# A change to a kernel

A Trainium2 kernel in Tile for eight cores. Each change is traced through the code before it is run; then its result is given, and at the end why.

## The inputs

From the reference program:

~~~python
D_MODEL = 1024
BATCH = 1
SEQ = 512
DEPTH = 2
GRID_W = 64
CTX_LEN = 256
N_DIFF_HEADS = 6
DIFF_HEAD_DIM = 64
DIFF_V_DIM = 2 * DIFF_HEAD_DIM
N_FOURIER_GROUPS = 4
FOURIER_GROUP_DIM = 64
ATTN_QK_W = N_DIFF_HEADS * 2 * DIFF_HEAD_DIM
ATTN_V_W = N_DIFF_HEADS * DIFF_V_DIM
FOURIER_W = N_FOURIER_GROUPS * FOURIER_GROUP_DIM
EVEN_IN_W = 2 * ATTN_QK_W + ATTN_V_W + FOURIER_W
EVEN_MIX_W = ATTN_V_W + FOURIER_W
CONV_K = 3
N_EXPERTS = 16
EC_CAPACITY_FACTOR = 2
D_EXPERT = 1024
ROPE_BASE = 10000.0
Q_BLOCK = 128
EPS = 1e-6
N_EVEN = (DEPTH + 1) // 2
N_ODD = DEPTH // 2
kernel_name = 'hybrid_diffattn_fourier_shortconv_ecmoe_dit'
_drawn_inputs = setup_float32
def setup_float32(seed: int = 0) -> dict:
    key = jax.random.key(0)
    ks = jax.random.split(key, 24)
    def nrm(k, shape, s):
        return jax.random.normal(k, shape, jnp.float32) * s
    D = D_MODEL
    return {
        'x': nrm(ks[0], (BATCH, SEQ, D), 1.0),
        'c': nrm(ks[1], (BATCH, D), 1.0),
        'ctx': nrm(ks[2], (BATCH, CTX_LEN, D), 1.0),
        'c_ctx': nrm(ks[3], (D,), 1.0),
        'ada_w': nrm(ks[4], (DEPTH, D, 6 * D), 0.5 * D ** -0.5),
        'ada_b': nrm(ks[5], (DEPTH, 6 * D), 0.02),
        'norm_mix': 1.0 + nrm(ks[6], (DEPTH, D), 0.02),
        'norm_ffn': 1.0 + nrm(ks[7], (DEPTH, D), 0.02),
        'attn_w_in': nrm(ks[8], (N_EVEN, D, EVEN_IN_W), D ** -0.5),
        'attn_q_norm': 1.0 + nrm(ks[9], (N_EVEN, DIFF_HEAD_DIM), 0.02),
        'attn_k_norm': 1.0 + nrm(ks[10], (N_EVEN, DIFF_HEAD_DIM), 0.02),
        'lam_q1': nrm(ks[11], (N_EVEN, DIFF_HEAD_DIM), 0.1),
        'lam_k1': nrm(ks[12], (N_EVEN, DIFF_HEAD_DIM), 0.1),
        'lam_q2': nrm(ks[13], (N_EVEN, DIFF_HEAD_DIM), 0.1),
        'lam_k2': nrm(ks[14], (N_EVEN, DIFF_HEAD_DIM), 0.1),
        'attn_subln': 1.0 + nrm(ks[15], (N_EVEN, DIFF_V_DIM), 0.02),
        'attn_w_out': nrm(ks[16], (N_EVEN, EVEN_MIX_W, D), EVEN_MIX_W ** -0.5),
        'conv_w_in': nrm(ks[17], (N_ODD, D, 3 * D), D ** -0.5),
        'conv_w': nrm(ks[18], (N_ODD, CONV_K, D), CONV_K ** -0.5),
        'conv_w_out': nrm(ks[19], (N_ODD, D, D), D ** -0.5),
        'router_w': nrm(ks[20], (DEPTH, D, N_EXPERTS), D ** -0.5),
        'moe_w_gate': nrm(ks[21], (DEPTH, N_EXPERTS, D, D_EXPERT), D ** -0.5),
        'moe_w_up': nrm(ks[22], (DEPTH, N_EXPERTS, D, D_EXPERT), D ** -0.5),
        'moe_w_down': nrm(ks[23], (DEPTH, N_EXPERTS, D_EXPERT, D), D_EXPERT ** -0.5),
    }
def setup_float32(seed=0):
    import zlib
    import numpy as np
    out = dict(_drawn_inputs(seed))
    spreads = {}
    factors = {'norm_mix': 4.19,
     'norm_ffn': 6.275,
     'attn_q_norm': 8.0,
     'attn_k_norm': 8.0,
     'lam_k1': 6.627,
     'lam_q2': 7.221,
     'lam_k2': 8.0,
     'attn_subln': 8.0}
    for name, (base, spread) in spreads.items():
        noise = np.random.default_rng([zlib.crc32(name.encode()), seed]).standard_normal(out[name].shape)
        drawn = base * np.exp(spread * noise) if base else spread * noise
        out[name] = __import__('jax').numpy.asarray(drawn.astype(out[name].dtype))
    for name, factor in factors.items():
        out[name] = (out[name] * factor).astype(out[name].dtype)
    return out
def setup_inputs():
    return {k: jnp.asarray(v).astype(jnp.bfloat16) for k, v in setup_float32(0).items()}
~~~

## The kernel

This version passes the check below. Parts that the changes do not touch are left out, as marked.

~~~python
import numpy as np
from concourse import mybir
import concourse.bass as bass
F = mybir.dt
ACT = mybir.ActivationFunctionType
ALU = mybir.AluOpType
AX = mybir.AxisListType
GROUPS = [list(range(8))]
EPS = 1e-6
def input_shard_spec():
    a = ("core_a", "core_b", "hbm")
    return {
        "moe_w_gate": (None, a, None, None),
        "moe_w_up": (None, a, None, None),
        "moe_w_down": (None, a, None, None),
        "ada_w": (None, None, a),
        "ada_b": (None, a),
        "conv_w": (None, None, a),
# ... lines 19 to 25 stand in the diff
    f = inv[d % 16]
    isrow = (d < 32).astype(np.float32)
    sign = np.where((p % 32) < 16, -1.0, 1.0).astype(np.float32)
    r8 = np.arange(8, dtype=np.float32)
    c64 = np.arange(64, dtype=np.float32)
    cr = np.cos(f[:, None] * r8) * isrow[:, None]
    cc = np.cos(f[:, None] * c64) * (1 - isrow)[:, None]
    sr = np.sin(f[:, None] * r8) * (isrow * sign)[:, None]
    sc = np.sin(f[:, None] * c64) * ((1 - isrow) * sign)[:, None]
# ... lines 35 to 41 stand in the diff
    dft = dft.reshape(4, 128, 1024).transpose(1, 0, 2)
    k = np.arange(64)
    a64 = 2 * np.pi * ((k[:, None] * k[None, :]) % 64) / 64
    t64 = np.zeros((8, 64, 64), np.float16)
    for r in range(8):
        j = (r % 2) * 32 + np.arange(32)
        t64[r, :, :32] = np.cos(a64[:, j])
        t64[r, :, 32:] = -np.sin(a64[:, j])
    tok = 4 * p[:, None] + np.arange(4)[None, :]
    oth = (4 * np.arange(128)[None, :] + np.arange(4)[:, None]).reshape(-1)
    import ml_dtypes
    tb = np.where(oth[None, None, :] < tok[:, :, None], -1e-37, 0.0).astype(ml_dtypes.bfloat16)
    return c32, np.ascontiguousarray(dft), t64, tb
def kernel(tc, ins, outs):
# ... lines 56 to 63 left out
    V, S, P, T, Q = nc.vector, nc.scalar, nc.gpsimd, nc.tensor, nc.sync
    pid = nc.partition_id()
    es = contextlib.ExitStack()
    with es:
        cp = es.enter_context(tc.sbuf_pool(name="cp", bufs=1))
        wp = es.enter_context(tc.sbuf_pool(name="wp", bufs=1))
        ps = es.enter_context(tc.psum_pool(name="ps", bufs=1))
        def big(shape, dt, name):
            return ps.tile(shape, dt, name=name, tag="big", bufs=3)
        last = {}
        def chained(q, inst):
            prev = last.get(q)
            if prev is not None:
                tc.add_manual_dep(inst.ins, prev, mybir.DependencyInfo(mybir.DependencyClass.NoSync, mybir.DependencyReason.DATA))
            last[q] = inst.ins.name
            return inst
        def ld(out, in_):
            return chained("q", Q.dma_start(out=out, in_=in_))
        def sml(shape, dt, name):
            return ps.tile(shape, dt, name=name, tag="sml", bufs=2)
        def exchange(jobs, shared):
            with tc.collective(replica_groups=GROUPS, shared_outs=[s[:] for s in shared], sems=len(jobs)) as cc:
                for sem, (o, i, kw, acq) in zip(cc.sems, jobs):
                    inc = cc.remote_dma_broadcast_einops(o, i, remote_sem=sem, **kw)
                    cc.wait_inc(sem, inc, acquire=[acq])
        def col(ap, shape):
            return ap.unsqueeze(2).to_broadcast(shape)
        c32 = cp.tile([128, NC32], F.float32, name="c32")
        rows = cp.tile([32, 128], F.bfloat16, name="rows")
        rows2 = cp.tile([32, 128], F.bfloat16, name="rows2")
        ident_b = cp.tile([128, 128], F.bfloat16, name="ident_b")
        ident_h = cp.tile([128, 128], F.float16, name="ident_h")
        adaw = cp.tile([128, 8, 768], F.bfloat16, name="adaw", tag="adaw")
        adab = cp.tile([1, 2, 768], F.bfloat16, name="adab")
        asrc = ins["ada_w"][0].rearrange("(k p) f -> p k f", p=128)
        ld(rows[0:8], ins["c"][0].rearrange("(k p) -> k p", p=128))
        chained("act0", S.dma_start(out=rows[8:16], in_=ins["c_ctx"][:].rearrange("(k p) -> k p", p=128)))
        for n in range(4):
            ld(adaw[:, 2 * n:2 * n + 2], asrc[:, 2 * n:2 * n + 2])
        chained("act0", S.dma_start(out=rows[16:32], in_=ins["norm_mix"][:].rearrange("l (k p) -> (l k) p", p=128)))
        chained("act0", S.dma_start(out=adab[:], in_=ins["ada_b"][:].unsqueeze(0)))
        S.preload_act_table_set("natural_log_exp_and_others")
        at = tc.sbuf_pool(name="attn", bufs=1)
        A = at.__enter__()
# ... lines 108 to 121 stand in the diff
        mskn, msks = c32[0:4, o0 + 210:o0 + 211], c32[0:4, o0 + 211:o0 + 212]
        V.memset(rows2[:], 0.0)
# ... lines 124 to 140 stand in the diff
        T.transpose(prm_ps[:, 0:32], rows[:], ident_b[0:32, 0:32])
        prm = cp.tile([128, 64], F.float32, name="prm")
        cvec, nmix, nffn = prm[:, 0:16], prm[:, 16:32], prm[:, 32:48]
        gq, gk, subl = prm[:, 48:49], prm[:, 49:50], prm[:, 50:51]
        cw = prm[:, 51:54]
        V.tensor_copy(prm[:, 0:32], prm_ps[:, 0:32])
        sl = cp.tile([128, 16], F.float32, name="sl")
        S.activation(sl[:], cvec, ACT.Exp, scale=-1.0)
# ... lines 149 to 159 left out
        def ada(l, wt, nv):
            ad = sml([128, 6, 2 * nv], F.float32, "ad")
            for k in range(8):
                for j in range(6):
                    T.matmul(ad[:, j], lhsT=wt[:, k, j * 128:(j + 1) * 128], rhs=cv[:, 0:2 * nv, k], start=(k == 0 and j == 0), stop=False, skip_group_check=True)
            for j in range(6):
                T.matmul(ad[:, j], lhsT=adab[0:1, l, j * 128:(j + 1) * 128], rhs=bsel[:, 0:2 * nv], start=False, stop=True, skip_group_check=True)
            adl = cp.tile([128, 6, nv], F.float32, name=f"adl{l}")
            V.tensor_reduce(adl[:], ad[:].rearrange("p j (v h) -> p j v h", h=2), op=ALU.add, axis=AX.X)
            al = cp.tile([128, 8, 6, nv], F.float32, name=f"adall{l}")
            exchange([(al[:], adl[:], dict(repeat="R p j v -> S p R j v"), al[:])], [al])
# ... lines 171 to 183 stand in the diff
        ld_win(2)
        ld(wf[:], wsrc[:, :, bass.ds((pid // 2) * 64 + 2304, 64)])
        ld(t64[:], t64_d[bass.ds(pid, 1)].rearrange("a p f -> (a p) f"))
        ld(rows2[18:19], ins["attn_subln"][:])
        ld(rows2[19:22], ins["conv_w"][0])
        for n, nm in enumerate(["lam_q1", "lam_q2", "lam_k1", "lam_k2"]):
            ld(lamv[:, n], ins[nm][:])
        ld(xo[:], ins["x"][0, bass.ds(pid * 64, 64), :])
        dft = cp.tile([128, 4, 1024], F.float16, name="dft", tag="adaw")
        ld(dft[:], dft_d[:])
        wts = {}
        WN = ("moe_w_gate", "moe_w_up", "moe_w_down")
        def load_moe(l, j, nm, qs, pool, gate_src=None):
            if qs[0] == 0:
                wts[l, nm, j] = pool.tile([128, 8, 1024], F.bfloat16, name=f"w{nm}{l}{j}", tag=f"{nm}{j}", bufs=1)
            w = wts[l, nm, j]
            src = ins[nm][l, j].rearrange("(k p) f -> p k f", p=128)
            if gate_src is not None:
                V.tensor_copy(w[0:1, 2 * qs[0], 0:1], gate_src)
            for q in qs:
                ld(w[:, 2 * q:2 * q + 2], src[:, 2 * q:2 * q + 2])
        load_moe(0, 0, WN[0], range(4), wp)
        load_moe(0, 0, WN[1], range(4), wp)
        wo = cp.tile([128, 8, 1024], F.bfloat16, name="wo", tag="wo")
        ld(wo[:, 0:6], ins["attn_w_out"][0, 0:768].rearrange("(k p) f -> p k f", p=128))
        ld(wo[:, 6:8], ins["attn_w_out"][0, 768:1024].rearrange("(p u) f -> p u f", u=2))
        wrt = cp.tile([128, 2, 8, 16], F.bfloat16, name="wrt")
        ld(wrt[:], ins["router_w"][:].rearrange("l (k p) e -> p l k e", p=128))
        load_moe(0, 1, WN[0], range(4), wp)
        load_moe(0, 1, WN[1], range(4), wp)
# ... lines 214 to 219 stand in the diff
        junk = A.tile([128, 1024], F.bfloat16, name="junk", tag="junk")
        xT = cp.tile([128, 8, 768], F.bfloat16, name="xT", tag="T2")
# ... lines 222 to 389 stand in the diff
        V.tensor_reduce(ls[:], lm[:], op=ALU.add, axis=AX.X)
        S.activation(ls[:], ls[:], ACT.Exp)
        V.tensor_sub(ls[:, 0:1], ls[:, 1:2], ls[:, 0:1])
        V.tensor_scalar_add(ls[:, 0:1], ls[:, 0:1], -0.2)
        lps = sml([128, 1], F.float32, "lps")
        T.matmul(lps[:], lhsT=onesr[:], rhs=ls[:, 0:1], start=True, stop=True)
        neglam = cp.tile([128, 1], F.float32, name="neglam")
        V.tensor_copy(neglam[:], lps[:])
        subl8 = cp.tile([128, 1], F.float32, name="subl8")
        V.tensor_scalar(subl8[:], subl, 0.8, None, op0=ALU.mult)
        oT = cp.tile([128, 512], F.float16, name="oT")
        yF = cp.tile([32, 512], F.float16, name="yF")
        t2_ = A.tile([128, 8, 768], F.float16, name="t2_", tag="T1")
# ... lines 403 to 407 left out
        def pe_scores(*tiles):
            for im in tiles:
                sps[im] = big([128, 1024], F.float32, "sp")
            for o, n in ((0, 512), (512, 256)):
                for x, (qi, ki) in enumerate(((0, 0), (1, 0), (0, 1))):
                    for i, m in tiles:
                        r = slice(m * 64, (m + 1) * 64)
                        chained("pe", T.matmul(sps[i, m][:, o:o + n], lhsT=qhl[r, qi, i * 128:(i + 1) * 128], rhs=khl[r, ki, o:o + n], start=(x == 0), stop=(x == 2)))
        def dve_max(i, m):
            if m == 0:
                sms[i, "nb"] = A.tile([128, 2], F.float32, name="nb", tag="nb", bufs=2)
                sms[i, "sm"] = A.tile([128, 2], F.float32, name="sm", tag="sm", bufs=2)
            nb = sms[i, "nb"]
            chained("dve", V.reduce_max(nb[:, m:m + 1], sps[i, m][:, 0:768], axis=AX.X))
            chained("dve", V.tensor_scalar(nb[:, m:m + 1], nb[:, m:m + 1], nrq[:, i, m:m + 1], None, op0=ALU.mult))
        def act_exp(i, m):
            chained("act", S.activation(a2v[(2 * i + m) % 4], sps[i, m][:, 0:768], ACT.Exp, scale=rq[:, i, m:m + 1],
                                        bias=sms[i, "nb"][:, m:m + 1], accum_out=sms[i, "sm"][:, m:m + 1]))
        def dve_dg(i):
            sm = sms[i, "sm"]
            chained("dve", V.reciprocal(sm[:], sm[:]))
            for m in range(2):
                d0 = (2 * i + m) % 4 * 128
                dgs[i, m] = t2_[:, 6, d0:d0 + 128]
                if m == 0:
                    chained("dve", V.tensor_scalar(dgs[i, m], ident_h[:], sm[:, 0:1], None, op0=ALU.mult))
                else:
                    chained("dve", V.tensor_scalar(dgs[i, m], ident_h[:], sm[:, 1:2], neglam[:], op0=ALU.mult, op1=ALU.mult))
        def pe_probs(i):
            for h in range(2):
                aps = apss[i, h] = sml([128, 3, 128], F.float32, "aps")
# ... lines 439 to 443 left out
        def act_cp(i):
            chained("act", S.copy(aTv(i)[:, 0:3], apss[i, 0][:]))
        def dve_cp(i):
            chained("dve", V.tensor_copy(aTv(i)[:, 3:6], apss[i, 1][:]))
        def pe_pv(i):
            home = sps[i + 2, 1] if i < 2 else big([128, 1024], F.float32, "oo")
            oos[i] = home[:, 768:1024].rearrange("p (a q) -> p a q", a=2)
            for kt in range(6):
                chained("pe", T.matmul(oos[i][:, 0], lhsT=v16[:, kt], rhs=aTv(i)[:, kt], start=(kt == 0), stop=(kt == 5)))
        def act_sq(i):
            osq = orrs[i, "q"] = A.tile([128, 128], F.float16, name="osq", tag="osq", bufs=2)
            chained("act", S.activation(osq[:], oos[i][:, 0], ACT.Square, scale=0.125))
        def pe_ss(i):
            chained("pe", T.matmul(oos[i][:, 1], lhsT=ones_h[:], rhs=orrs[i, "q"][:], start=True, stop=True))
        def act_rs(i):
            orr = orrs[i] = A.tile([128, 128], F.float32, name="orr", tag="orr", bufs=2)
            chained("act", S.activation(orr[:], oos[i][:, 1], ACT.Ln, scale=64.0 / 128, bias=epsc[:]))
            chained("act", S.activation(orr[:], orr[:], ACT.Exp, scale=-0.5))
        def dve_o(i):
            chained("dve", V.scalar_tensor_tensor(oT[:, i * 128:(i + 1) * 128], oos[i][:, 0], subl8[:], orrs[i][:], op0=ALU.mult, op1=ALU.mult))
        def fourier():
            fps = big([32, 512], F.float32, "fps")
            for i in range(4):
                for h in range(2):
                    chained("pe", T.matmul(fps[:], lhsT=z16[:, i, h * 32:(h + 1) * 32], rhs=dft[:, i, h * 512:(h + 1) * 512], start=(i == 0 and h == 0), stop=(i == 3 and h == 1)))
            chained("act", S.mul(yF[:], fps[:], float(1.0 / np.sqrt(512.0 * 64.0))))
        pe_scores((0, 0), (0, 1))
        pe_scores((1, 0))
# ... lines 472 to 479 stand in the diff
        for i in range(4):
            if i < 3:
                act_exp(i + 1, 0)
            dve_dg(i)
            if i < 2:
                pe_scores((i + 2, 0))
# ... lines 486 to 494 left out
                dve_max(i + 2, 0)
            act_cp(i)
            dve_cp(i)
            if i > 0:
                dve_o(i - 1)
            if i == 3:
# ... lines 501 to 506 stand in the diff
        tb = cp.tile([128, 4, 512], F.bfloat16, name="tb")
        ld(tb[:], tb_d[:])
        adaw1 = cp.tile([128, 8, 768], F.bfloat16, name="adaw1", tag="T2")
        asrc1 = ins["ada_w"][1].rearrange("(k p) f -> p k f", p=128)
        for n in range(2):
            ld(adaw1[:, 4 * n:4 * n + 4], asrc1[:, 4 * n:4 * n + 4])
        wc = cp.tile([128, 8, 384], F.bfloat16, name="wc", tag="T3")
        csrc = ins["conv_w_in"][0].rearrange("(k p) f -> p k f", p=128)
        for n in range(3):
            ld(wc[:, :, n * 128:(n + 1) * 128], csrc[:, :, bass.ds(pid * 128 + n * 1024, 128)])
        xoT = cp.tile([128, 8, 64], F.float32, name="xoT")
        tp = sml([128, 8, 64], F.bfloat16, "tpo")
        for k in range(8):
            T.transpose(tp[:, k], xo[:, k * 128:(k + 1) * 128], ident_b[0:64, 0:64])
        S.copy(xoT[:], tp[:])
        wr32 = cp.tile([128, 2, 8, 16], F.float32, name="wr32")
        V.tensor_copy(wr32[:], wrt[:])
        def router_prep(l, ad, nm):
            af = affine(ad, l, 3, 0, "af" + nm, nffn)
            aw = cp.tile([128, 8, 16], F.float32, name="aw" + nm)
            V.tensor_mul(aw[:], wr32[:, l], col(af[:], [128, 8, 16]))
            sp = sml([64, 16], F.float32, "shr")
            for m in range(8):
                T.matmul(sp[:], lhsT=chunk(ad, 3)[:, m:m + 1].to_broadcast([128, 64]), rhs=wr32[:, l, m], start=(m == 0), stop=(m == 7))
            sb = cp.tile([64, 16], F.float32, name="shrb" + nm)
            V.tensor_copy(sb[:], sp[:])
            return af, aw, sb
        rp0 = router_prep(0, ad0, "a")
        at.__exit__(None, None, None)
        B = es.enter_context(tc.sbuf_pool(name="late", bufs=1))
        oTr = cp.tile([128, 8, 64], F.float16, name="oTr")
        yFr = cp.tile([128, 2, 64], F.float16, name="yFr")
# ... lines 539 to 543 left out
        load_moe(0, 1, WN[2], range(4), B, oTr[0:1, 0, 0:1])
        def out_proj(w, rhs_k, gcol, xin, nm, order):
            x1 = cp.tile(B3, F.float32, name="x1" + nm)
            for h in range(2):
                yp = sml([128, 4, 64], F.float32, "yp" + nm)
# ... lines 549 to 552 left out
                for mm in range(4):
                    m = 4 * h + mm
                    V.scalar_tensor_tensor(x1[:, m], yp[:, mm], gcol[:, m:m + 1], xin[:, m], op0=ALU.mult, op1=ALU.add)
            return x1
        def moe(l, x1, rp, sh, gcol, nm, hooks):
            af, aw, shrb = rp
            sqs = B.tile(B3, F.bfloat16, name="nsq", tag="nsq", bufs=1)
            lgm = big([64, 32], F.float32, "lgm")
            lg, ms = lgm[:, 0:16], lgm[:, 16:17]
            htp = big([64, 1024], F.float32, "htp")
            for m in range(8):
                chained("act", S.activation(sqs[:, m], x1[:, m], ACT.Square))
                chained("pe", T.matmul(lg, lhsT=x1[:, m], rhs=aw[:, m], start=(m == 0), stop=(m == 7), skip_group_check=True))
                chained("pe", T.transpose(htp[:, m * 128:(m + 1) * 128], x1[:, m], ident))
            for m in range(8):
                chained("pe", T.matmul(ms, lhsT=sqs[:, m], rhs=mean_b[:, 0:1], start=False, stop=(m == 7), skip_group_check=True))
            r64 = B.tile([64, 1], F.float32, name="r64", tag="r64", bufs=1)
            chained("act", S.activation(r64[:], ms, ACT.Ln, bias=epsc[0:64]))
            chained("act", S.activation(r64[:], r64[:], ACT.Exp, scale=-0.5))
            lgs = B.tile([64, 16], F.float32, name="lgs", tag="lgs", bufs=1)
            chained("dve", V.scalar_tensor_tensor(lgs[:], lg, r64[:], shrb[:], op0=ALU.mult, op1=ALU.add))
            mx = B.tile([64, 1], F.float32, name="mx", tag="mx", bufs=1)
            chained("dve", V.tensor_reduce(mx[:], lgs[:], op=ALU.max, axis=AX.X, negate=True))
            aff = B.tile([64, 16], F.float32, name="aff", tag="aff", bufs=1)
            asum = B.tile([64, 1], F.float32, name="asum", tag="asum", bufs=1)
            chained("act", S.activation(aff[:], lgs[:], ACT.Exp, bias=mx[:], accum_out=asum[:]))
            hm = B.tile([64, 1024], F.float16, name="hm", tag="hm", bufs=1)
            chained("act", S.mul(hm[:, 512:1024], htp[:, 512:1024], r64[:]))
            chained("act", S.preload_act_table_set("silu_and_others"))
            chained("dve", V.reciprocal(asum[:], asum[:]))
            chained("dve", V.tensor_scalar(aff[:], aff[:], asum[:], None, op0=ALU.mult))
            chained("dve", V.tensor_scalar_mul(hm[:, 0:512], htp[:, 0:512], r64[:]))
            acol = B.tile([128, 4, 2], F.float32, name="acol", tag="acol", bufs=1)
            hall = B.tile([128, 4, 1024], F.float16, name="hall", tag="X1", bufs=1)
# ... lines 587 to 591 left out
            for j in range(2):
                ar = sml([128, 4, 128], F.float32, "ar")
                ars.append(ar)
                for i in range(4):
                    chained("pe", T.transpose(ar[:, i], acol[:, i, j:j + 1].to_broadcast([128, 128]), ident))
            rank = B.tile([128, 4, 2], F.float32, name="rank", tag="rank", bufs=1)
            cj = B.tile([128, 512], F.bfloat16, name="cj", tag="cj", bufs=1)
            sel = B.tile([128, 4, 2, 64], F.float16, name="sel", tag="sel", bufs=1)
            selg = B.tile([128, 4, 2, 64], F.float16, name="selg", tag="selg", bufs=1)
            xg = big([128, 8, 128], F.float32, "xg")
            for i in range(4):
                for j in range(2):
                    chained("dve", V.scalar_tensor_tensor(cj[:], ars[j][:].rearrange("p a q -> p (a q)"), acol[:, i, j:j + 1], tb[:, i],
                                                          op0=ALU.subtract, op1=ALU.is_gt, accum_out=rank[:, i, j:j + 1]))
                chained("dve", V.tensor_tensor(sel[:, i], iota.unsqueeze(1).to_broadcast([128, 2, 64]), col(rank[:, i], [128, 2, 64]), op=ALU.is_equal))
# ... lines 607 to 609 left out
            P.tensor_mul(selg[:].rearrange("p i j s -> p (i j) s"), sel[:].rearrange("p i j s -> p (i j) s"),
                         col(acol[:].rearrange("p i j -> p (i j)"), [128, 8, 64]))
            xg16 = B.tile([128, 8, 128], F.float16, name="xg16", tag="xg16", bufs=1)
            for m in range(4):
                chained("dve", V.tensor_scalar(xg16[:, m], xg[:, m], af[:, m:m + 1], sh[:, m:m + 1], op0=ALU.mult, op1=ALU.add))
# ... lines 615 to 657 left out
            for pr in range(4):
# ... lines 659 to 663 left out
                i_ = cps[:].rearrange("p m (s t) -> p m s t", s=8)
# ... lines 665 to 762 left out
        tp = sml([64, 1024], F.bfloat16, "otp")
# ... lines 764 to 775 left out
~~~

## The check

Each version is built for the chip and then run in the instruction-level simulator with its race detector on. The run must end, and the outputs must be finite and agree with the reference within bounds. A version can fail by a data race, a semaphore race, a deadlock, NaN or inf, wrong values, a read of memory that it has not written, or a refusal by the build. The simulator fills memory that was never written with NaN and refuses most reads of bytes that still belong to an earlier tile. Tile gives a tile its slot at its first write; tiles of one tag take their slots in the order in which the code first writes them, while other ready work may be reordered; a deadlock over slots is found when the kernel is built.

## Change 1, to the kernel above

~~~diff
--- before.py
+++ after.py
@@ -19,7 +19,6 @@
     }
 def _tables():
     p = np.arange(128)
-    ident = np.eye(128, dtype=np.float32)
     block = (p[:, None] // 64 == p[None, :] // 64).astype(np.float32)
     inv = 10000.0 ** (-np.arange(16, dtype=np.float32) / 16)
     d = p % 64
@@ -35,7 +34,7 @@
     sel2 = np.stack([(p < 64), (p >= 64)], 1).astype(np.float32)
     iota = np.broadcast_to(np.arange(64, dtype=np.float32), (128, 64))
     masks = np.stack([p == 3, p == 1], 1).astype(np.float32)
-    c32 = np.concatenate([ident, block, cr, cc, sr, sc, sel2, iota, masks], 1).astype(np.float32)
+    c32 = np.concatenate([block, cr, cc, sr, sc, sel2, iota, masks], 1).astype(np.float32)
     t = np.arange(512)
     ang = 2 * np.pi * ((t[:, None] * t[None, :]) % 512) / 512
     dft = np.concatenate([np.cos(ang), np.sin(ang)], 1).astype(np.float16)
@@ -108,14 +107,13 @@
         xs = A.tile([128, 6, 1024], F.bfloat16, name="xs", tag="T1")
         xsrc = ins["x"][0].rearrange("(i p) d -> p i d", p=128)
         ld(xs[:, 0:2], xsrc[:, 0:2])
-        ld(xs[:, 2:4], xsrc[:, 2:4])
         win = cp.tile([128, 8, 384], F.bfloat16, name="win", tag="T3")
         wf = A.tile([128, 8, 64], F.bfloat16, name="wf")
         t64 = A.tile([64, 64], F.float16, name="t64")
         xo = A.tile([64, 1024], F.bfloat16, name="xo")
         lamv = cp.tile([1, 4, 64], F.bfloat16, name="lamv")
-        ident, block = c32[:, 0:128], c32[:, 128:256]
-        o0 = 256
+        block = c32[:, 0:128]
+        o0 = 128
         cr, cc_, sr, sc_ = (c32[:, o0:o0 + 8], c32[:, o0 + 8:o0 + 72], c32[:, o0 + 72:o0 + 80], c32[:, o0 + 80:o0 + 144])
         sel2 = c32[:, o0 + 144:o0 + 146]
         iota = c32[:, o0 + 146:o0 + 210]
@@ -124,17 +122,18 @@
         epsc = cp.tile([128, 1], F.float32, name="epsc")
         V.memset(epsc[:], EPS)
         idf = A.tile([128, 128], F.float32, name="idf", tag="nhi")
+        ident_ = cp.tile([128, 128], F.float32, name="ident")
+        ident = ident_[:]
         P.iota(idf[:], pattern=[[1, 128]], base=0, channel_multiplier=-1, allow_small_or_imprecise_dtypes=True)
         V.tensor_scalar(ident_b[:], idf[:], 0.0, None, op0=ALU.is_equal)
         V.tensor_scalar(ident_h[:], idf[:], 0.0, None, op0=ALU.is_equal)
+        V.tensor_scalar(ident, idf[:], 0.0, None, op0=ALU.is_equal)
         mean_b = cp.tile([128, 128], F.bfloat16, name="mean_b")
         V.memset(mean_b[:], 1.0 / 1024)
         ones_h = cp.tile([128, 128], F.float16, name="ones_h")
         V.memset(ones_h[:], 1.0)
         onesr = cp.tile([1, 128], F.float32, name="onesr")
         V.memset(onesr[:], 1.0)
-        ones4 = cp.tile([128, 4], F.float32, name="ones4")
-        V.memset(ones4[:], 1.0)
         epsw = cp.tile([4, 128], F.bfloat16, name="epsw")
         V.memset(epsw[:], 0.25 * 64 * EPS)
         prm_ps = sml([128, 64], F.bfloat16, "prm_ps")
@@ -171,13 +170,14 @@
             return al[:].rearrange("p R j v -> p (R j) v"), adl
         ad0, adl0 = ada(0, adaw, 2)
         wsrc = ins["attn_w_in"][0].rearrange("(k p) f -> p k f", p=128)
-        V.tensor_copy(win[0:1, 0, 128:129], adl0[0:1, 0, 0:1])
+        V.tensor_copy(xs[0:1, 2, 0:1], adl0[0:1, 0, 0:1])
         def ld_win(n):
             ld(win[:, :, n * 128:(n + 1) * 128], wsrc[:, :, bass.ds(pid * 128 + n * 768, 128)])
+        ld(xs[:, 2:4], xsrc[:, 2:4])
         ld_win(1)
         ld(c32[:], c32_d[:])
+        ld(xs[:, 4:6], ins["ctx"][0].rearrange("(i p) d -> p i d", p=128))
         ld_win(0)
-        ld(xs[:, 4:6], ins["ctx"][0].rearrange("(i p) d -> p i d", p=128))
         ld(rows2[0:16], ins["norm_ffn"][:].rearrange("l (k p) -> (l k) p", p=128))
         for r, nm in ((16, "attn_q_norm"), (17, "attn_k_norm")):
             ld(rows2[r:r + 1].rearrange("a (b c) -> a b c", b=2), ins[nm][:].unsqueeze(1).to_broadcast([1, 2, 64]))
@@ -214,6 +214,15 @@
         load_moe(0, 0, WN[2], range(4), wp)
         def chunk(a, c, v=0):
             return a[:, c * 8:(c + 1) * 8, v]
+        def pe(*a_, **k_):
+            return chained("pe", T.matmul(*a_, **k_))
+        def act(*a_, **k_):
+            return chained("act", S.activation(*a_, **k_))
+        def affine(src, l, c_sh, v, nm, which, mul=1.0):
+            a = cp.tile([128, 8], F.float32, name=nm)
+            V.tensor_scalar(a[:], chunk(src, c_sh + 1, v), 1.0, mul, op0=ALU.add, op1=ALU.mult)
+            V.tensor_mul(a[:], a[:], which[:, l * 8:(l + 1) * 8])
+            return a
         ssq = A.tile([128, 6], F.float32, name="ssq")
         rsx = A.tile([128, 6], F.float32, name="rsx")
         nrx = A.tile([128, 6], F.float32, name="nrx")
@@ -222,168 +231,219 @@
         nrow4 = A.tile([4, 768], F.bfloat16, name="nrow4")
         n2row = A.tile([4, 768], F.bfloat16, name="n2row")
         nhi = A.tile([4, 768], F.bfloat16, name="nhi", tag="nhi")
-        nps = big([128, 1024], F.float32, "nps")
-        def token_stats(a, b):
-            S.activation(ssq[:, a:b], ssq[:, a:b], ACT.Ln, scale=1.0 / 1024, bias=epsc[:])
-            S.activation(nrx[:, a:b], ssq[:, a:b], ACT.Exp, scale=0.5)
-            S.activation(rsx[:, a:b], ssq[:, a:b], ACT.Exp, scale=-0.5)
-            for i in range(a, b):
-                dg = A.tile([128, 128], F.float32, name="dg", tag="dg", bufs=2)
-                V.tensor_scalar_mul(dg[:], ident_b[:], nrx[:, i:i + 1])
-                T.matmul(nps[0:4, i * 128:(i + 1) * 128], lhsT=ones4[:], rhs=dg[:], start=True, stop=True)
-            n = slice(a * 128, b * 128)
-            V.tensor_copy(nhi[:, n], nps[0:4, n])
-            V.scalar_tensor_tensor(nrow4[:, n], nhi[:, n], mskn, nps[0:4, n], op0=ALU.mult, op1=ALU.subtract)
-            S.activation(n2row[:, n], nps[0:4, n], ACT.Square)
-        for i in range(6):
-            S.activation(junk[:], xs[:, i], ACT.Square, accum_out=ssq[:, i:i + 1])
-            tp = sml([128, 8, 128], F.bfloat16, "tp")
-            for k in range(8):
-                T.transpose(tp[:, k], xs[:, i, k * 128:(k + 1) * 128], ident_b[:])
-            V.tensor_copy(xT[:, :, i * 128:(i + 1) * 128], tp[:])
-            if i == 3:
-                token_stats(0, 4)
-        token_stats(4, 6)
-        def affine(src, l, c_sh, v, nm, which, mul=1.0):
-            a = cp.tile([128, 8], F.float32, name=nm)
-            V.tensor_scalar(a[:], chunk(src, c_sh + 1, v), 1.0, mul, op0=ALU.add, op1=ALU.mult)
-            V.tensor_mul(a[:], a[:], which[:, l * 8:(l + 1) * 8])
-            return a
-        ax = affine(ad0, 0, 0, 0, "ax", nmix)
-        ac = affine(ad0, 0, 0, 1, "ac", nmix)
         sh4 = A.tile([128, 2, 8, 4], F.bfloat16, name="sh4")
-        for v in range(2):
-            V.tensor_copy(sh4[:, v], col(chunk(ad0, 0, v), [128, 8, 4]))
-            V.tensor_sub(sh4[:, v, :, 2], chunk(ad0, 0, v), sh4[:, v, :, 0])
         whi = A.tile([128, 8, 384], F.bfloat16, name="whi", tag="T4")
         wlo = A.tile([128, 8, 384], F.bfloat16, name="wlo", tag="T5")
         wvx = A.tile([128, 8, 192], F.float16, name="wvx")
         wvc = A.tile([128, 8, 128], F.float16, name="wvc")
-        for k in range(8):
-            S.mul(whi[:, k, 0:128], win[:, k, 128:256], ax[:, k:k + 1])
-            V.scalar_tensor_tensor(wlo[:, k, 0:128], win[:, k, 128:256], ax[:, k:k + 1], whi[:, k, 0:128], op0=ALU.mult, op1=ALU.subtract)
-        for k in range(8):
-            S.mul(whi[:, k, 128:256], win[:, k, 0:128], ax[:, k:k + 1])
-            V.scalar_tensor_tensor(wlo[:, k, 128:256], win[:, k, 0:128], ax[:, k:k + 1], whi[:, k, 128:256], op0=ALU.mult, op1=ALU.subtract)
-        for k in range(8):
-            S.mul(whi[:, k, 256:384], win[:, k, 128:256], ac[:, k:k + 1])
-            V.scalar_tensor_tensor(wlo[:, k, 256:384], win[:, k, 128:256], ac[:, k:k + 1], whi[:, k, 256:384], op0=ALU.mult, op1=ALU.subtract)
-        wfT = A.tile([64, 8, 128], F.bfloat16, name="wfT", tag="junk")
-        tp = sml([64, 8, 128], F.bfloat16, "tpf")
-        for k in range(8):
-            T.transpose(tp[:, k], wf[:, k], ident_b[:])
-        S.copy(wfT[:], tp[:])
-        gp = sml([128, 8, 64], F.float32, "gp")
-        for k in range(8):
-            T.matmul(gp[:, k], lhsT=wfT[:, k], rhs=t64[:], start=True, stop=True)
-        G = A.tile([128, 8, 64], F.float16, name="G")
-        S.copy(G[:], gp[:])
-        for k in range(8):
-            P.tensor_scalar(wvx[:, k, 0:128], win[:, k, 256:384], ax[:, k:k + 1], None, op0=ALU.mult)
-            P.tensor_scalar(wvx[:, k, 128:192], G[:, k], ax[:, k:k + 1], None, op0=ALU.mult)
-        for k in range(8):
-            P.tensor_scalar(wvc[:, k], win[:, k, 256:384], ac[:, k:k + 1], None, op0=ALU.mult)
-        cosT = A.tile([128, 8, 64], F.float32, name="cosT")
-        sinT = A.tile([128, 8, 64], F.float32, name="sinT")
-        P.tensor_tensor(cosT[:], col(cr, [128, 8, 64]), cc_.unsqueeze(1).to_broadcast([128, 8, 64]), op=ALU.add)
-        P.tensor_tensor(sinT[:], col(sr, [128, 8, 64]), sc_.unsqueeze(1).to_broadcast([128, 8, 64]), op=ALU.add)
-        cosT, sinT = cosT[:].rearrange("p a b -> p (a b)"), sinT[:].rearrange("p a b -> p (a b)")
-        t1_ = A.tile([128, 2, 1280], F.float32, name="qksq", tag="T1")
+        s1 = wp.tile([128, 4096], F.float32, name="s1", tag="moe_w_down0", bufs=1)
+        s2 = wp.tile([128, 4096], F.float32, name="s2", tag="moe_w_up1", bufs=1)
+        s3 = wp.tile([128, 4096], F.float32, name="s3", tag="moe_w_gate1", bufs=1)
+        t1_ = s2[:, 0:2560].rearrange("p (a b) -> p a b", a=2)
         qk, sq = t1_[:, 0], t1_[:, 1]
         srow4 = A.tile([4, 832], F.bfloat16, name="srow4")
         shi = A.tile([4, 832], F.bfloat16, name="shi", tag="nhi")
+        rkf = s3[:, 0:1536].rearrange("p (a b) -> p a b", a=2)
+        rk, kf = rkf[:, 0], rkf[:, 1]
+        rt = s1[:, 2048:3584].rearrange("p (a b) -> p a b", a=3)
+        khl = A.tile([128, 2, 768], F.float16, name="khl", tag="khl")
+        qhl = A.tile([128, 2, 512], F.bfloat16, name="qhl")
+        wtmp = [s1[:, 1024 * n:1024 * n + 1024].rearrange("p (a b) -> p a b", a=8) for n in range(2)]
+        rq = A.tile([128, 4, 2], F.float32, name="rq")
+        nrq = A.tile([128, 4, 2], F.float32, name="nrq")
+        shuf = [(i + 16) % 32 for i in range(32)]
+        cosf, sinf = s2[:, 2560:3072], s2[:, 3072:3584]
+        cosT, sinT = (t_.rearrange("p (a b) -> p a b", a=8) for t_ in (cosf, sinf))
+        v16 = A.tile([128, 6, 128], F.float16, name="v16")
+        z16 = A.tile([128, 4, 64], F.float16, name="z16")
         kp = big([128, 1024], F.float32, "kp")
-        qp = big([128, 512], F.float32, "qp")
         swp = big([128, 1024], F.float32, "swp")
-        def proj(dst, n0, n, wc):
-            for hl, w in ((0, whi), (1, wlo)):
-                for k in range(8):
-                    T.matmul(dst, lhsT=w[:, k, wc:wc + 128], rhs=xT[:, k, n0:n0 + n], start=(hl == 0 and k == 0), stop=False)
+        qs = big([128, 1024], F.float32, "qs")
+        qp, ssk = qs[:, 0:512], qs[:, 512:1024]
+        def xt(i):
+            tp = sml([128, 8, 128], F.bfloat16, "tp")
+            for k in range(8):
+                chained("pe", T.transpose(tp[:, k], xs[:, i, k * 128:(k + 1) * 128], ident_b[:]))
+            chained("dve", V.tensor_copy(xT[:, :, i * 128:(i + 1) * 128], tp[:]))
+        def square(i):
+            act(junk[:], xs[:, i], ACT.Square, accum_out=ssq[:, i:i + 1])
+        def norms(a, b):
+            act(ssq[:, a:b], ssq[:, a:b], ACT.Ln, scale=1.0 / 1024, bias=epsc[:])
+            act(nrx[:, a:b], ssq[:, a:b], ACT.Exp, scale=0.5)
+        def norm_rows(a, b):
+            nps = sml([4, (b - a) * 128], F.float32, "nps")
+            for i in range(a, b):
+                pe(nps[:, (i - a) * 128:(i - a + 1) * 128], lhsT=nrx[:, i:i + 1].to_broadcast([128, 4]), rhs=ident, start=True, stop=True)
+            return nps
+        def norm_out(nps, a, b):
+            n = slice(a * 128, b * 128)
+            chained("act", S.copy(nhi[:, n], nps[:]))
+            chained("dve", V.scalar_tensor_tensor(nrow4[:, n], nhi[:, n], mskn, nps[:], op0=ALU.mult, op1=ALU.subtract))
+        def norm_sq(nps, a, b):
+            act(n2row[:, a * 128:b * 128], nps[:], ACT.Square)
+        def wmul(eng, q, tmp, src, a):
+            for h in range(2):
+                k = slice(4 * h, 4 * h + 4)
+                chained(q, eng.tensor_tensor(tmp[:, k], src[:, k], col(a[:, k], [128, 4, 128]), op=ALU.mult))
+        def whi_(tmp, c, h):
+            k = slice(4 * h, 4 * h + 4)
+            chained("act", S.copy(whi[:, k, c:c + 128], tmp[:, k]))
+        def wlo_(eng, q, tmp, c):
+            for h in range(2):
+                k = slice(4 * h, 4 * h + 4)
+                chained(q, eng.tensor_tensor(wlo[:, k, c:c + 128], tmp[:, k], whi[:, k, c:c + 128], op=ALU.subtract))
+        def proj(dst, w, n0, n, wc, first):
+            for k in range(8):
+                pe(dst, lhsT=w[:, k, wc:wc + 128], rhs=xT[:, k, n0:n0 + n], start=(first and k == 0), stop=False)
         def shift(dst, n0, n, s0):
-            T.matmul(dst, lhsT=srow4[:, s0:s0 + 128], rhs=nrow4[:, n0:n0 + n], start=False, stop=True)
-        def evac(a, n, src, g):
-            S.mul(qk[:, a:a + n], src, g)
-            S.activation(sq[:, a:a + n], src, ACT.Square)
+            pe(dst, lhsT=srow4[:, s0:s0 + 128], rhs=nrow4[:, n0:n0 + n], start=False, stop=True)
         def srows(v, o, w0, w1):
             for k in range(8):
-                T.matmul(swp[0:4, o:o + w1 - w0], lhsT=sh4[:, v, k], rhs=win[:, k, w0:w1], start=(k == 0), stop=(k == 7))
-        def srows_out(a, b):
-            S.copy(shi[:, a:b], swp[0:4, a:b])
-            V.scalar_tensor_tensor(srow4[:, a:b], shi[:, a:b], msks, swp[0:4, a:b], op0=ALU.mult, op1=ALU.subtract)
+                pe(swp[0:4, o:o + w1 - w0], lhsT=sh4[:, v, k], rhs=win[:, k, w0:w1], start=(k == 0), stop=(k == 7))
+        def srows_out(a, b, src):
+            chained("act", S.copy(shi[:, a:b], src))
+            chained("dve", V.scalar_tensor_tensor(srow4[:, a:b], shi[:, a:b], msks, src, op0=ALU.mult, op1=ALU.subtract))
+        def sums(dst, a, n):
+            pe(dst, lhsT=block, rhs=sq[:, a:a + n], start=True, stop=False)
+            pe(dst, lhsT=epsw[:], rhs=n2row[:, a:a + n], start=False, stop=True)
+        def rinv(dst, src, scale):
+            act(dst, src, ACT.Ln, scale=scale)
+            act(dst, dst, ACT.Exp, scale=-0.5)
+        def dve(i_):
+            return chained("dve", i_)
+        def pool(i_):
+            return chained("pool", i_)
+        for i in range(2):
+            xt(i)
+            square(i)
+        for i in range(2, 4):
+            xt(i)
+            square(i)
+        norms(0, 4)
+        nps0 = norm_rows(0, 4)
+        ax = affine(ad0, 0, 0, 0, "ax", nmix)
+        wmul(V, "dve", wtmp[0], win[:, :, 128:256], ax)
+        ac = affine(ad0, 0, 0, 1, "ac", nmix)
+        for v in range(2):
+            dve(V.tensor_copy(sh4[:, v], col(chunk(ad0, 0, v), [128, 8, 4])))
+            dve(V.tensor_sub(sh4[:, v, :, 2], chunk(ad0, 0, v), sh4[:, v, :, 0]))
+        wmul(P, "pool", wtmp[1], win[:, :, 128:256], ac)
+        whi_(wtmp[0], 0, 0)
+        whi_(wtmp[0], 0, 1)
+        wlo_(V, "dve", wtmp[0], 0)
+        proj(kp[:, 0:512], whi, 0, 512, 0, True)
+        srows(0, 128, 128, 256)
+        norm_out(nps0, 0, 4)
+        square(4)
+        srows_out(128, 256, swp[0:4, 128:256])
+        norm_sq(nps0, 0, 4)
+        proj(kp[:, 0:512], wlo, 0, 512, 0, False)
+        shift(kp[:, 0:512], 0, 512, 128)
+        pool(P.tensor_tensor(cosT, col(cr, [128, 8, 64]), cc_.unsqueeze(1).to_broadcast([128, 8, 64]), op=ALU.add))
+        pool(P.tensor_tensor(sinT, col(sr, [128, 8, 64]), sc_.unsqueeze(1).to_broadcast([128, 8, 64]), op=ALU.add))
         prm_p2 = sml([128, 32], F.bfloat16, "prm_p2")
-        T.transpose(prm_p2[:], rows2[:], ident_b[0:32, 0:32])
-        V.tensor_copy(prm[:, 32:54], prm_p2[:, 0:22])
-        proj(kp[:, 0:512], 0, 512, 0)
-        srows(0, 0, 0, 384)
-        srows(1, 512, 128, 384)
-        srows_out(0, 384)
-        srows_out(512, 768)
-        shift(kp[:, 0:512], 0, 512, 128)
-        evac(0, 512, kp[:, 0:512], gk)
-        proj(qp[:], 0, 512, 128)
-        shift(qp[:], 0, 512, 0)
-        evac(768, 512, qp[:], gq)
-        ssk = big([128, 1024], F.float32, "ssk")
-        def sums(a, n):
-            T.matmul(ssk[:, a:a + n], lhsT=block, rhs=sq[:, a:a + n], start=True, stop=False)
-            T.matmul(ssk[:, a:a + n], lhsT=epsw[:], rhs=n2row[:, a:a + n], start=False, stop=True)
-        proj(kp[:, 512:768], 512, 256, 256)
+        chained("pe", T.transpose(prm_p2[:], rows2[:], ident_b[0:32, 0:32]))
+        dve(V.tensor_copy(prm[:, 32:54], prm_p2[:, 0:22]))
+        wmul(V, "dve", wtmp[0], win[:, :, 0:128], ax)
+        whi_(wtmp[1], 256, 0)
+        whi_(wtmp[1], 256, 1)
+        xt(4)
+        xt(5)
+        whi_(wtmp[0], 128, 0)
+        act(sq[:, 0:512], kp[:, 0:512], ACT.Square)
+        whi_(wtmp[0], 128, 1)
+        wlo_(V, "dve", wtmp[0], 128)
+        chained("act", S.mul(qk[:, 0:512], kp[:, 0:512], gk))
+        proj(qp, whi, 0, 512, 128, True)
+        sums(ssk, 0, 512)
+        rinv(rk[:, 0:512], ssk, 1.0 / 64)
+        srows(0, 0, 0, 128)
+        srows(1, 512, 128, 256)
+        def rope(a, dst, tmp):
+            pool(P.tensor_mul(dst, qk[:, a:a + 512], cosf))
+            dve(V.stream_shuffle(tmp, qk[:, a:a + 512], shuf))
+            dve(V.tensor_mul(tmp, tmp, sinf))
+            return lambda: dve(V.tensor_add(dst, dst, tmp))
+        add_k = rope(0, kf[:, 0:512], rt[:, 0])
+        wlo_(V, "dve", wtmp[1], 256)
+        srows_out(0, 128, swp[0:4, 0:128])
+        srows_out(512, 640, swp[0:4, 512:640])
+        square(5)
+        norms(4, 6)
+        proj(qp, wlo, 0, 512, 128, False)
+        shift(qp, 0, 512, 0)
+        nps1 = norm_rows(4, 6)
+        pool(P.tensor_tensor(wvx[:, :, 0:128], win[:, :, 256:384], col(ax[:], [128, 8, 128]), op=ALU.mult))
+        add_k()
+        dve(V.tensor_mul(kf[:, 0:512], kf[:, 0:512], rk[:, 0:512]))
+        norm_out(nps1, 4, 6)
+        norm_sq(nps1, 4, 6)
+        chained("act", S.mul(qk[:, 768:1280], qp, gq))
+        qf = rt[:, 2]
+        add_q = rope(768, qf, rt[:, 1])
+        act(sq[:, 768:1280], qp, ACT.Square)
+        chained("act", S.copy(khl[:, 0, 0:512], kf[:, 0:512]))
+        proj(kp[:, 512:768], whi, 512, 256, 256, True)
+        proj(kp[:, 512:768], wlo, 512, 256, 256, False)
         shift(kp[:, 512:768], 512, 256, 512)
-        sums(0, 512)
-        evac(512, 256, kp[:, 512:768], gk)
-        srv = sml([4, 64], F.float32, "srv")
-        for k in range(8):
-            T.matmul(srv[:], lhsT=sh4[:, 0, k], rhs=G[:, k], start=(k == 0), stop=(k == 7))
-        S.copy(shi[:, 384:448], srv[:])
-        V.scalar_tensor_tensor(srow4[:, 384:448], shi[:, 384:448], msks, srv[:], op0=ALU.mult, op1=ALU.subtract)
-        sums(512, 256)
-        rkf = cp.tile([128, 2, 768], F.float32, name="rkf", tag="T3")
-        rk, kf = rkf[:, 0], rkf[:, 1]
-        for a, b in ((0, 512), (512, 768)):
-            S.activation(rk[:, a:b], ssk[:, a:b], ACT.Ln, scale=1.0 / 64)
-            S.activation(rk[:, a:b], rk[:, a:b], ACT.Exp, scale=-0.5)
-        ssq_ps = ssk[:, 768:776].rearrange("p (a b) -> p a b", a=4)
+        srows(0, 256, 256, 384)
+        srows(1, 640, 256, 384)
+        act(sq[:, 512:768], kp[:, 512:768], ACT.Square)
+        chained("act", S.mul(qk[:, 512:768], kp[:, 512:768], gk))
+        skc = sml([128, 272], F.float32, "skc")
+        ssq_ps = skc[:, 256:264].rearrange("p (a b) -> p a b", a=4)
+        sums(skc[:, 0:256], 512, 256)
         for i in range(4):
-            T.matmul(ssq_ps[:, i], lhsT=sq[:, 768 + i * 128:768 + (i + 1) * 128], rhs=sel2, start=True, stop=False)
-            T.matmul(ssq_ps[:, i], lhsT=n2row[:, i * 128:(i + 1) * 128], rhs=epsw[:, 0:2], start=False, stop=True)
-        rq = A.tile([128, 4, 2], F.float32, name="rq")
-        nrq = A.tile([128, 4, 2], F.float32, name="nrq")
-        S.activation(rq[:], ssq_ps, ACT.Ln)
-        S.activation(rq[:], rq[:], ACT.Exp, scale=-0.5)
-        V.tensor_scalar(nrq[:], rq[:], -1.0, None, op0=ALU.mult)
-        shuf = [(i + 16) % 32 for i in range(32)]
-        rt = A.tile([128, 3, 512], F.float32, name="rt", tag="T4")
-        khl = A.tile([128, 2, 768], F.float16, name="khl", tag="T5")
-        qhl = A.tile([128, 2, 512], F.bfloat16, name="qhl")
-        def rope(a, dst, tmp):
-            V.stream_shuffle(tmp, qk[:, a:a + 512], shuf)
-            P.tensor_mul(dst, qk[:, a:a + 512], cosT)
-            V.tensor_mul(tmp, tmp, sinT)
-            V.tensor_add(dst, dst, tmp)
-        rope(0, kf[:, 0:512], rt[:, 0])
-        V.tensor_mul(kf[:, 0:512], kf[:, 0:512], rk[:, 0:512])
-        S.copy(khl[:, 0, 0:512], kf[:, 0:512])
-        V.tensor_sub(khl[:, 1, 0:512], kf[:, 0:512], khl[:, 0, 0:512])
-        qf = rt[:, 2]
-        rope(768, qf, rt[:, 1])
-        S.copy(qhl[:, 0], qf)
-        V.tensor_sub(qhl[:, 1], qf, qhl[:, 0])
-        V.tensor_mul(kf[:, 512:768], qk[:, 512:768], rk[:, 512:768])
-        S.copy(khl[:, 0, 512:768], kf[:, 512:768])
-        V.tensor_sub(khl[:, 1, 512:768], kf[:, 512:768], khl[:, 0, 512:768])
-        v16 = A.tile([128, 6, 128], F.float16, name="v16")
-        z16 = A.tile([128, 4, 64], F.float16, name="z16")
-        def v_proj(i):
-            vp = sml([128, 192], F.float32, "vp")
-            n = 192 if i < 4 else 128
-            w = wvx if i < 4 else wvc
-            s0 = 256 if i < 4 else 640
+            pe(ssq_ps[:, i], lhsT=sq[:, 768 + i * 128:768 + (i + 1) * 128], rhs=sel2, start=True, stop=False)
+            pe(ssq_ps[:, i], lhsT=n2row[:, i * 128:(i + 1) * 128], rhs=epsw[:, 0:2], start=False, stop=True)
+        dve(V.tensor_sub(khl[:, 1, 0:512], kf[:, 0:512], khl[:, 0, 0:512]))
+        add_q()
+        rinv(rk[:, 512:768], skc[:, 0:256], 1.0 / 64)
+        chained("act", S.copy(qhl[:, 0], qf))
+        dve(V.tensor_mul(kf[:, 512:768], qk[:, 512:768], rk[:, 512:768]))
+        dve(V.tensor_sub(qhl[:, 1], qf, qhl[:, 0]))
+        chained("act", S.copy(khl[:, 0, 512:768], kf[:, 512:768]))
+        dve(V.tensor_sub(khl[:, 1, 512:768], kf[:, 512:768], khl[:, 0, 512:768]))
+        rinv(rq[:], ssq_ps, 1.0)
+        dve(V.tensor_scalar(nrq[:], rq[:], -1.0, None, op0=ALU.mult))
+        act(rsx[:], ssq[:], ACT.Exp, scale=-0.5)
+        srows_out(256, 384, swp[0:4, 256:384])
+        srows_out(640, 768, swp[0:4, 640:768])
+        pool(P.tensor_tensor(wvc[:], win[:, :, 256:384], col(ac[:], [128, 8, 128]), op=ALU.mult))
+        def v_proj(h):
+            vp = sml([128, 3, 128], F.float32, "vp")
+            for j in range(3):
+                i = 3 * h + j
+                w, s0 = (wvx, 256) if i < 4 else (wvc, 640)
+                for k in range(8):
+                    pe(vp[:, j], lhsT=xT[:, k, i * 128:(i + 1) * 128], rhs=w[:, k, 0:128], start=(k == 0), stop=False)
+                pe(vp[:, j], lhsT=nrow4[:, i * 128:(i + 1) * 128], rhs=srow4[:, s0:s0 + 128], start=False, stop=True)
+                chained("act", S.mul(v16[:, i], vp[:, j], rsx[:, i:i + 1]))
+        def z_proj():
+            wfT = A.tile([64, 8, 128], F.bfloat16, name="wfT", tag="junk")
+            tp = sml([64, 8, 128], F.bfloat16, "tpf")
             for k in range(8):
-                chained("pe", T.matmul(vp[:, 0:n], lhsT=xT[:, k, i * 128:(i + 1) * 128], rhs=w[:, k, 0:n], start=(k == 0), stop=False))
-            chained("pe", T.matmul(vp[:, 0:n], lhsT=nrow4[:, i * 128:(i + 1) * 128], rhs=srow4[:, s0:s0 + n], start=False, stop=True))
-            chained("act", S.mul(v16[:, i], vp[:, 0:128], rsx[:, i:i + 1]))
-            if i < 4:
-                chained("act", S.mul(z16[:, i], vp[:, 128:192], rsx[:, i:i + 1]))
+                chained("pe", T.transpose(tp[:, k], wf[:, k], ident_b[:]))
+            chained("act", S.copy(wfT[:], tp[:]))
+            gp = sml([128, 8, 64], F.float32, "gp")
+            for k in range(8):
+                pe(gp[:, k], lhsT=wfT[:, k], rhs=t64[:], start=True, stop=True)
+            G = A.tile([128, 8, 64], F.float16, name="G")
+            chained("act", S.copy(G[:], gp[:]))
+            pool(P.tensor_tensor(wvx[:, :, 128:192], G[:], col(ax[:], [128, 8, 64]), op=ALU.mult))
+            return G
+        def z_rows(G):
+            srv = sml([4, 64], F.float32, "srv")
+            for k in range(8):
+                pe(srv[:], lhsT=sh4[:, 0, k], rhs=G[:, k], start=(k == 0), stop=(k == 7))
+            srows_out(384, 448, srv[:])
+        def z_out():
+            zp = sml([128, 4, 64], F.float32, "zp")
+            for i in range(4):
+                for k in range(8):
+                    pe(zp[:, i], lhsT=xT[:, k, i * 128:(i + 1) * 128], rhs=wvx[:, k, 128:192], start=(k == 0), stop=False)
+                pe(zp[:, i], lhsT=nrow4[:, i * 128:(i + 1) * 128], rhs=srow4[:, 384:448], start=False, stop=True)
+                chained("act", S.mul(z16[:, i], zp[:, i], rsx[:, i:i + 1]))
         lm = cp.tile([1, 2, 64], F.float32, name="lm")
         V.tensor_mul(lm[:], lamv[:, 0:2], lamv[:, 2:4])
         ls = cp.tile([1, 2], F.float32, name="ls")
@@ -472,8 +532,8 @@
         dve_max(0, 0)
         act_exp(0, 0)
         dve_max(0, 1)
-        for i in range(6):
-            v_proj(i)
+        v_proj(0)
+        v_proj(1)
         act_exp(0, 1)
         pe_scores((1, 1))
         dve_max(1, 0)
@@ -501,6 +561,11 @@
                 fourier()
             pe_pv(i)
             act_sq(i)
+            if i == 0:
+                Gz = z_proj()
+            if i == 1:
+                z_rows(Gz)
+                z_out()
         pe_ss(3)
         act_rs(3)
         dve_o(3)
~~~

### Trace

1. Hunks in order.
- Tables: `ident` leaves `c32`; offsets go from 256 to 128.
- `ld(xs[:, 2:4], ...)` moves later; `block = c32[:, 0:128]`.
- `ident_` becomes a `cp` tile [128,128] fp32 made from `idf`; `ones4` goes.
- The gate copy after `ada` goes into `xs` instead of `win`; the order of queue loads shifts.
- Helpers `pe`, `act`, `affine` are added.
- The large hunk: `s1`, `s2`, `s3` in `wp` under tags `moe_w_down0`, `moe_w_up1`, `moe_w_gate1`; `khl` gets its own tag; PSUM `kp`, `swp`, `qs` under "big" and `nps`, `skc`, `vp`, `zp` under "sml"; all work is chained on "pe", "act", "dve", "pool"; token norms are split into tokens 0–3 and 4–5, with shift rows between them.
- `v_proj` runs twice instead of six times; `z_proj`, `z_rows`, `z_out` move into the attention loop over `i`.

2. Table offsets. The concatenation is now block 128, cr 8, cc 64, sr 8, sc 64, sel2 2, iota 64, masks 2. From `o0 = 128`: cr at 0, cc at 8, sr at 72, sc at 80, sel2 at 144, iota at 146, masks at 210 and 211. The total is 128 + 212 = 340. The line that sets `NC32` is left out, and the verdict does not rest on it. The order agrees with the slices.

3. Who writes `ident` before its first read? `V.tensor_scalar(ident, idf[:], 0.0, None, op0=ALU.is_equal)` writes all 128 columns; `norm_rows` reads it later. An fp32 output on VectorE in SBUF is legal. `idf` has tag "nhi" in pool A, and its three readers come at once, so its slot can pass to the next tile of that tag.

4. The gate in `xs`: `V.tensor_copy(xs[0:1, 2, 0:1], adl0[0:1, 0, 0:1])` writes one element, and the later load of `xs[:, 2:4]` overwrites it. Tile orders the two writes by their overlap. `xt(2)` follows the load in code, so it reads loaded data.

5. New operands. `nrx[:, i:i + 1].to_broadcast([128, 4])` against `ident` is an fp32 pair with K=128, M=4, N=128; the product puts nrx of token q in column q of four rows, as the old diagonal did. Pool's new products read `win`, `ax`, `ac`, `G`, all SBUF, so GpSimd never touches PSUM. `nps` spans 512 fp32, one bank; `skc` spans 272, one bank; `ssq_ps` takes columns 256–263 of it.

6. PSUM slots. "big" has three: `kp`, `swp`, `qs` fill them. `pe_scores` asks for the next after the last accesses of `kp` and others in code order. "sml" has two: tp(2), tp(3), `nps0`, then `prm_p2` takes tp(3)'s slot, and tp(4) takes that of `nps0` after `norm_out(nps0, 0, 4)` and `norm_sq(nps0, 0, 4)`. Both stand before `xt(4)` in code, and ACT's chain has nothing ahead of them that needs tp(4). No cycle arises there by itself.

7. SBUF tag "nhi", in pool A with `bufs=1`. Three tiles name it: `idf`, `nhi` (`[4, 768]`) and `shi` (`shi = A.tile([4, 832], F.bfloat16, name="shi", tag="nhi")`). They share one slot, so question: are all accesses to `nhi` over before `shi` is first written? In the earlier code both calls of `token_stats` came before `srows_out`, so they were. In the new code the order is:
- `norm_out(nps0, 0, 4)`: `chained("act", S.copy(nhi[:, n], nps[:]))` with n = 0:512, then the DVE read of that part;
- `srows_out(128, 256, swp[0:4, 128:256])`: `chained("act", S.copy(shi[:, a:b], src))`, the first write of `shi`;
- further on `srows_out(0, 128, ...)` and `srows_out(512, 640, ...)` write `shi`;
- then `norm_out(nps1, 4, 6)`: `S.copy(nhi[:, n], nps[:])` with n = 512:768, and a DVE read of it.
So `nhi` is still to be written and read after `shi` has begun.

8. Following that with the slot. At the first `shi` write the only slot of "nhi" belongs to `nhi`. Its release depends on every accessor of the tile, including the copy into columns 512:768 and the DVE `scalar_tensor_tensor` that reads them. That copy is on the "act" chain behind the `shi` copy: `chained` calls `tc.add_manual_dep(inst.ins, prev, ...)` with each act instruction depending on the one before. Thus: `shi` copy waits for release of `nhi`; release waits for `nhi[512:768]` copy; that copy waits, through the chain of `norm_sq`, `whi_`, `square(5)` and `norms(4, 6)`, for the `shi` copy. That is a closed cycle.

9. Could reordering open it? Tile may move ready work, but the chain edges fix the ACT order. Data adds a second path: the copy needs `nps1`, whose matmuls are on the "pe" chain behind `shift(kp[:, 0:512], 0, 512, 128)`, which reads `srow4[:, 128:256]`, which the DVE op makes from `shi`. So even without the ACT edge the cycle stands.

10. Scratch tiles. `s1` has tag "moe_w_down0", `s2` "moe_w_up1", `s3` "moe_w_gate1", each with `bufs=1` in `wp`. Does a weight hold these slots already? `load_moe(0, 1, WN[0], range(4), wp)`, `load_moe(0, 1, WN[1], range(4), wp)` and `load_moe(0, 0, WN[2], range(4), wp)` all stand earlier in the code and write tiles with precisely those tags. Sizes match (4096 × 4 = 16384 bytes, 8 × 1024 × 2 = 16384 bytes), so the space is equal, but the order is not: the weights come first.

11. `s1`'s first write is `wmul(V, "dve", wtmp[0], ...)`. It must wait until every accessor of the layer-0 down weight has run. The expert products that read these weights lie in left-out lines, so their position is not shown. If they follow attention as `moe` suggests, they depend on scores that depend on `wtmp`, and this is a second cycle. The finding of step 8 does not need it.

12. Remaining places. `rkf` leaves tag T3, so `wc` follows `win` there, after the last read of `win` by the `wvc` product. `wfT` under "junk" follows `square(5)`. `z16` is written in `z_out` at i == 1, ahead of `fourier()` at a later trip. `v_proj` covers `i = 3 * h + j` from 0 to 5, so all six blocks of `v16` are written before `pe_pv`. No fault in these.

13. Weighing. The `nhi`/`shi` cycle lies entirely in printed lines and holds on every schedule; the scratch tags probably add another, possibly met first. Both are of one kind: a wait for a slot that nothing can free, which is found when the kernel is built. No race or wrong value can precede it, since nothing runs. The forecast is a deadlock.

Verdict before the run: it deadlocks (chance of passing: 3 in 100).

### Result

The version deadlocked.

~~~text
concourse.bass_interp.DeadlockException: Deadlock detected!
Tile s1_298 (needed by I-375, InstTensorTensor from kernel.py::287) is waiting for a slot of tag 'moe_w_down0' of pool 'wp' (bufs=1); all of that tag's slots are held by wmoe_w_down00_280.
Tile adaw1_958 (needed by I-959, InstDMACopy from kernel.py::80) is waiting for a slot of tag 'T2' of pool 'cp' (bufs=1); all of that tag's slots are held by xT_289.
If the tiles on a line above must be live at the same time, raise bufs= for their tag or give some of them another tag.
Core 0, ins I-367, InstTensorTensor from kernel.py::287 deadlocked waiting for instruction I-366, InstTensorTensor from kernel.py::287 to start in instruction I-367
Core 0, ins I-371, InstTensorCopy from kernel.py::328 deadlocked waiting for instruction I-367, InstTensorTensor from kernel.py::287 to start in instruction I-371
Core 0, ins I-372, InstTensorTensor from kernel.py::329 deadlocked waiting for instruction I-371, InstTensorCopy from kernel.py::328 to complete in instruction I-372
Core 0, ins I-373, InstTensorCopy from kernel.py::328 deadlocked waiting for instruction I-372, InstTensorTensor from kernel.py::329 to start in instruction I-373
Core 0, ins I-374, InstTensorTensor from kernel.py::329 deadlocked waiting for instruction I-373, InstTensorCopy from kernel.py::328 to complete in instruction I-374
Core 0, ins I-376, InstTensorTensor from kernel.py::287 deadlocked waiting for instruction I-375, InstTensorTensor from kernel.py::287 to start in instruction I-376
Core 0, ins I-377, InstTensorCopy from kernel.py::290 deadlocked waiting for instruction I-366, InstTensorTensor from kernel.py::287 to complete in instruction I-377
Core 0, ins I-378, InstTensorCopy from kernel.py::290 deadlocked waiting for instruction I-367, InstTensorTensor from kernel.py::287 to complete in instruction I-378
[cut]
~~~

## Trying a fix

Steps 10 and 11 found the named wait: `s1_298` needs `moe_w_down0`, held by `wmoe_w_down00_280`; `s2` and `s3` repeat it. Steps 7 to 9 found the `nhi`/`shi` cycle. The loads must follow the scratch, and `shi` needs its own slot.

~~~diff
--- before.py
+++ after.py
@@ -210,7 +210,4 @@
         wrt = cp.tile([128, 2, 8, 16], F.bfloat16, name="wrt")
         ld(wrt[:], ins["router_w"][:].rearrange("l (k p) e -> p l k e", p=128))
-        load_moe(0, 1, WN[0], range(4), wp)
-        load_moe(0, 1, WN[1], range(4), wp)
-        load_moe(0, 0, WN[2], range(4), wp)
         def chunk(a, c, v=0):
             return a[:, c * 8:(c + 1) * 8, v]
@@ -243,5 +240,5 @@
         qk, sq = t1_[:, 0], t1_[:, 1]
         srow4 = A.tile([4, 832], F.bfloat16, name="srow4")
-        shi = A.tile([4, 832], F.bfloat16, name="shi", tag="nhi")
+        shi = A.tile([4, 832], F.bfloat16, name="shi", tag="shi")
         rkf = s3[:, 0:1536].rearrange("p (a b) -> p a b", a=2)
         rk, kf = rkf[:, 0], rkf[:, 1]
@@ -445,4 +442,7 @@
                 pe(zp[:, i], lhsT=nrow4[:, i * 128:(i + 1) * 128], rhs=srow4[:, 384:448], start=False, stop=True)
                 chained("act", S.mul(z16[:, i], zp[:, i], rsx[:, i:i + 1]))
+        load_moe(0, 1, WN[0], range(4), wp)
+        load_moe(0, 1, WN[1], range(4), wp)
+        load_moe(0, 0, WN[2], range(4), wp)
         lm = cp.tile([1, 2, 64], F.float32, name="lm")
         V.tensor_mul(lm[:], lamv[:, 0:2], lamv[:, 2:4])
~~~

Every use of `s1`, `s2` and `s3` now precedes the weight loads, so each slot is freed by work that needs no weight. `nhi` and `shi` no longer wait for each other. The separate `shi` slot adds 1664 bytes per partition, while the change freed 4096 for the cosines and 1024 for `dg` and added 3072 for `khl`, so space should suffice. A hidden slot cycle around `z_proj` or in left-out lines remains possible. Chance of passing: 82 in 100.

The patched version passed the check.

The run confirms that with the two mends together no wait for a slot is left open, and that the `T2` line needed no edit of its own; neither was run alone, and the patched version was not run on a chip. The patch cures the fault for the check and keeps the borrowed slots. It gives up issuing those three weight loads ahead of the scratch work. That the layer-0 weight is read only after attention rests on left-out lines. No other printed place needs a mend. The try's 1664 bytes are the new `shi` slot alone: the slot of "nhi" shrinks from 1664 to 1536 bytes without `shi`, so the pool grows by 1536.

## Why change 1 failed

Two tiles of one tag with `bufs=1` take the slot in the order in which the code first writes them, and the first keeps it until its last access. In change 1 `load_moe(0, 0, WN[2], range(4), wp)` writes the weight tile of `moe_w_down0` before `wmul` first writes `s1` under that tag. The scratch waits for the weight's last reader, and the expert products that read the weight stand after attention, which needs the scratch. Before the change the rotary and key scratch lay in pool `A` and tag "T3", away from the expert weights, and both `token_stats` calls ended with `nhi` before `srows_out` began with `shi`.

On a chip. The build stops while the instructions are being ordered, so no program exists and nothing reaches a chip.

The trace in hindsight. The forecast was right, but its leading cause was not the reported one. Steps 7 to 9 decided it through `nhi`/`shi`, while the message names the scratch slot, which steps 10 and 11 had only as a conditional second cycle resting on left-out expert lines. The result settles that doubt for the slot of `s1`: the weight holds it and does not release it.

The `nhi`/`shi` cycle follows from printed lines but is not named in the printed part of the message. No run tested it alone; the patched version has neither fault.

Step 1 is false in listing as altered that the "token norms are split into tokens 0–3 and 4–5": these are 128-token blocks, tokens 0–511 and 512–767, and the old `token_stats(0, 4)` and `token_stats(4, 6)` already split them so. Step 1 also counts `affine` among the added helpers, though the diff only moves it, and its two VectorE operations are not chained, so "all work is chained" is too wide.

To carry over. When scratch tiles borrow the tag of another tile with `bufs=1`, check which of the two the code writes first, and whether any access of the first one, read or write, depends on the second; do the same when reordering interleaves two tiles of one tag.
